# A change to a kernel

A Trainium2 kernel in raw Bass. Each change is traced through the code before it is run; then its result is given, and at the end why.

## The inputs

From the reference program:

~~~python
D_MODEL = 1024
BATCH = 1
SEQ = 256
DEPTH = 1
GRID_W = 64
CTX_LEN = 256
N_MIXERS = 2
N_HEADS = 16
HEAD_DIM = D_MODEL // N_HEADS
NA_MAX_ROWS = 8
NA_COLS = 16
POOL_SIZES = (2, 4, 8, 16)
N_POOL_GROUPS = len(POOL_SIZES)
POOL_GROUP_DIM = D_MODEL // N_POOL_GROUPS
N_EXPERTS = 32
TOP_K = 4
D_EXPERT = D_MODEL
SWIGLU_LIMIT = 7.0
SWIGLU_ALPHA = 1.702
RMS_EPS = 1e-6
N_ATTN_LAYERS = (DEPTH + N_MIXERS - 1) // N_MIXERS
N_POOL_LAYERS = DEPTH // N_MIXERS
kernel_name = 'hybrid_natten_pool_moe_dit'
_drawn_inputs = setup_inputs
def setup_inputs(seed: int = 0) -> dict:
    key = jax.random.key(seed)
    ks = jax.random.split(key, 20)
    f32 = jnp.float32
    D = D_MODEL
    nrm = lambda k, shape, s: jax.random.normal(k, shape, f32) * s
    return {
        'x': nrm(ks[0], (BATCH, SEQ, D), 1.0),
        'c': nrm(ks[1], (BATCH, D), 1.0),
        'ctx': nrm(ks[2], (BATCH, CTX_LEN, D), 1.0),
        'c_ctx': nrm(ks[3], (D,), 1.0),
        'ada_w': nrm(ks[4], (DEPTH, D, 6 * D), 0.5 * D ** -0.5),
        'ada_b': nrm(ks[5], (DEPTH, 6 * D), 0.02),
        'norm_g': 1.0 + nrm(ks[6], (DEPTH, 4, D), 0.05),
        'na_w_qkv': nrm(ks[7], (N_ATTN_LAYERS, D, 3 * D), D ** -0.5),
        'na_w_o': nrm(ks[8], (N_ATTN_LAYERS, D, D), D ** -0.5),
        'na_rpb': nrm(ks[9], (N_ATTN_LAYERS, N_HEADS, 2 * NA_MAX_ROWS - 1, 2 * NA_COLS - 1), 0.1),
        'pool_w': nrm(ks[10], (N_POOL_LAYERS, N_POOL_GROUPS, POOL_GROUP_DIM, POOL_GROUP_DIM), POOL_GROUP_DIM ** -0.5),
        'pool_b': nrm(ks[11], (N_POOL_LAYERS, N_POOL_GROUPS, POOL_GROUP_DIM), 0.02),
        'pool_scale': 1.0 + nrm(ks[12], (N_POOL_LAYERS, D), 0.1),
        'moe_w_router': nrm(ks[13], (DEPTH, D, N_EXPERTS), D ** -0.5),
        'moe_b_router': nrm(ks[14], (DEPTH, N_EXPERTS), 0.01),
        'moe_w_up': nrm(ks[15], (DEPTH, N_EXPERTS, D, 2 * D_EXPERT), D ** -0.5),
        'moe_b_up': nrm(ks[16], (DEPTH, N_EXPERTS, 2 * D_EXPERT), 0.02),
        'moe_w_down': nrm(ks[17], (DEPTH, N_EXPERTS, D_EXPERT, D), D_EXPERT ** -0.5),
        'moe_b_down': nrm(ks[18], (DEPTH, N_EXPERTS, D), 0.02),
    }
def setup_inputs(seed=0):
    import zlib
    import numpy as np
    out = dict(_drawn_inputs(seed))
    spreads = {}
    factors = {'na_rpb': 4.332, 'moe_b_up': 8.0, 'moe_b_down': 8.0, 'moe_b_router': 2.778}
    for name, (base, spread) in spreads.items():
        noise = np.random.default_rng([zlib.crc32(name.encode()), seed]).standard_normal(out[name].shape)
        drawn = base * np.exp(spread * noise) if base else spread * noise
        out[name] = __import__('jax').numpy.asarray(drawn.astype(out[name].dtype))
    for name, factor in factors.items():
        out[name] = (out[name] * factor).astype(out[name].dtype)
    return out
~~~

## The kernel

This version passes the check below. Parts that the changes do not touch are left out, as marked.

~~~python
from contextlib import ExitStack
import concourse.bass as bass
import numpy as np
from concourse import mybir
from concourse.alu_op_type import AluOpType as ALU
F32 = mybir.dt.float32
F32R = mybir.dt.float32r
BF16 = mybir.dt.bfloat16
I32 = mybir.dt.int32
ACT = mybir.ActivationFunctionType
AX = mybir.AxisListType
P = 128
D = 1024
TOK = 256
CTX = 256
KC = D // P
HEADS, HD = 16, 64
GRID_W, ROWS, WIN = 64, 4, 16
RPB_ROWS, RPB_COLS = 15, 31
E, TOPK = 32, 4
SLOTS = 64
TWICE = (6, 14, 22)
HALVES = (2, 4, 9, 11, 17, 19, 26, 28)
HALF_SLOTS = SLOTS // 2
SMALL_SHARE = TOK * TOPK * len(HALVES) // (E - 2)
MAX_EXTRA = SMALL_SHARE // (HALF_SLOTS + 1) + (TOK * TOPK - SMALL_SHARE) // (SLOTS + 1) + 1
SECOND = E - 1
FIXED_PLACES = E - 1
PLACE_OF = [p for p in range(FIXED_PLACES) for _ in range(2 if p in TWICE else 1)] + [FIXED_PLACES]
FIXED = len(PLACE_OF) - 1
NCOL = FIXED + 1 + MAX_EXTRA + 1
EPS = 1e-6
NEG = -1.0e30
NOT_A_LOGIT = -3.0e38
LIMIT, ALPHA = 7.0, 1.702
HALF = 512
RING = 12
ADA0, QK, VV, ADA1, ADA2, WO, EXP = 0, 8, 16, 20, 28, 36, 40
PER, UPS = 6, 4
BUFS = 9
BIAS_SLOTS, BIAS_ROWS = 10, 6
def build(nc, x, c, ctx_in, c_ctx, ada_w, ada_b, norm_g, w_qkv, w_o, rpb, w_router, b_router,
          w_up, b_up, w_down, b_down, out):
    with ExitStack() as st:
        def sb(name, shape, dt=F32):
            return st.enter_context(nc.sbuf_tensor(name, shape, dt))
        def also(name, shape):
            with nc.sbuf_tensor(name, shape, F32R) as tensor:
                return tensor
        def sem(name):
            return st.enter_context(nc.semaphore(name))
        pair = [st.enter_context(nc.psum_tensor(f"pair{i}", [P, 2, HALF], F32)) for i in range(4)]
        bank = [pair[i // 2][:, i % 2, :] for i in range(8)]
        ring_low = also("ring_low", [P, RING, 2048])
# ... lines 55 to 65 left out
        acc = hT_mem[:, 2048:4096].rearrange("p (t d) -> p t d", t=2)
# ... lines 67 to 81 left out
        y_high, y_low = v_round[:, 3072:3584], hT_low_mem[:, 512:1024]
# ... lines 83 to 89 left out
        tmp = v_mem[:, 0:2048].rearrange("p (t d) -> p t d", t=2)
        junk = v_mem[:, 2048:3072]
# ... lines 92 to 97 left out
        gate1, shift2, scale2, gate2 = mod
# ... lines 99 to 114 left out
        ident = sb("ident", [P, P])
        ones = sb("ones", [P, P])
        before = sb("before", [P, P])
# ... lines 118 to 154 left out
        gate_slot = sb("gate_slot", [P, 1])
        zeros = sb("zeros", [1, P + HALF], BF16)
        rank_col = sb("rank_col", [P, 2, NCOL])
        gate_col = sb("gate_col", [P, 2, NCOL])
        block_no = sb("block_no", [E, NCOL])
        whose_i = sb("whose_i", [1, NCOL], I32)
        total_i = sb("total_i", [1, 1], I32)
        turn = sb("turn", [E, NCOL])
        turn_rank = sb("turn_rank", [E, NCOL])
        middle, last_one, number = sb("middle", [E, 1]), sb("last_one", [E, 1]), sb("number", [E, 1])
        slot_in = [sem(f"slot_in{i}") for i in range(RING)]
        expert_in = [sem(f"expert_in{j}") for j in range(PER)]
        ring_free = sem("ring_free")
        split_step, x_split, ctx_high, ctx_split = sem("split_step"), sem("x_split"), sem("ctx_high"), sem("ctx_split")
        w_split, split_used = sem("w_split"), sem("split_used")
        in_g0, gcol_ready, cols_ready = sem("in_g0"), sem("gcol_ready"), sem("cols_ready")
        rowsT_done, mod_dve, mod_act = sem("rowsT_done"), sem("mod_dve"), sem("mod_act")
        in_c, in_adab, in_x, in_ctx = sem("in_c"), sem("in_adab"), sem("in_x"), sem("in_ctx")
        in_router, in_gain, in_res = sem("in_router"), sem("in_gain"), sem("in_res")
        in_bdown, in_bup, out_done = sem("in_bdown"), sem("in_bup"), sem("out_done")
        in_bias = [sem(f"in_bias{i}") for i in range(BIAS_SLOTS)]
        pool_step = sem("pool_step")
        consts = sem("consts")
        dve_step = sem("dve_step")
        adab_zero = sem("adab_zero")
# ... lines 180 to 199 left out
        tables_ready, rank_ready, bsel_ready, bup_split = sem("tables_ready"), sem("rank_ready"), sem("bsel_ready"), sem("bup_split")
# ... lines 201 to 209 left out
        part_done, acc_done = sem("part_done"), sem("acc_done")
        gated, fin_ready = sem("gated"), sem("fin_ready")
        def chunk_here(eng, n):
            eng.wait_ge(slot_in[n % RING], 16 * (n // RING + 1))
        def expert_chunk_here(eng, p, j):
            eng.wait_ge(expert_in[j], p * 16 + 16)
        def slot_of(n):
            return (n + 8) % RING
        def tiles(b):
            rows = HALF_SLOTS if isinstance(b, int) and b < FIXED and PLACE_OF[b] in HALVES else SLOTS
            return P // rows, rows, D * rows // P
        def expert_chunk(p, j):
            i = (PER * p + j) % BUFS
            if i == 0:
                return kT_mem[:, :]
            if i == 1:
                return tokens[:, :, :].rearrange("p a d -> p (a d)")
            if i == 8:
                return late[:, :]
            return ring[:, 2 * i - 4:2 * i - 2, :].rearrange("p s n -> p (s n)")
        def proj_here(eng, i):
            if i % 8 == 7:
                eng.wait_ge(split_used, i + 1)
            else:
                eng.wait_ge(proj_done, i + 1 - i // 8)
        def step_columns(s):
            what, k = s // KC, s % KC
            if what < 2:
                return slot_of(QK + k), slice(D * what, D * what + D)
            return slot_of(VV + k // 2), slice(D * (k % 2), D * (k % 2) + D)
        def token_rows(src):
            return src[0].rearrange("(t p) d -> p t d", p=P)
        def by_row(t):
            return t.rearrange("p (r c) -> p r c", c=GRID_W)
        def backwards(t):
            return by_row(t)[:, :, ::-1]
        def wchunk(n):
            return ring[:, slot_of(n), :]
        def wpair(n, i):
            return ring[:, slot_of(n + i // 2), D * (i % 2):D * (i % 2) + D]
        def load_bias(eng, h):
            s = h % BIAS_SLOTS
            for half in range(2):
                first = (h * RPB_ROWS + 5 - half) * RPB_COLS + 15 - (GRID_W - 1)
                src = bass.AP(rpb.tensor, first, [[1, GRID_W], [RPB_COLS, BIAS_ROWS], [1, GRID_W]])
                dst = bias[64 * half:64 * half + 64, s, :]
                eng.dma_start(dst.rearrange("p (i c) -> p i c", i=BIAS_ROWS), src).then_inc(in_bias[s], 16)
        def number_of_blocks(eng):
            eng.wait_ge(tables_ready, 1)
            return eng.value_load(total_i[0:1, 0:1], min_val=FIXED + 1, max_val=FIXED + 1 + MAX_EXTRA)
        LAST_BANKS = ((6, 7), (0, 1))
        TR_BANK = [2 + i % 6 for i in range(8)]
        BC1 = [(0, 0), (0, 1), (0, 2), (0, 3)]
        DUOS = HEADS
        MASK_AT = [5 + i for i in range(HEADS - BIAS_SLOTS)]
        BC_AT = [1, 3, 5, 7]
        ADA2_AT = 10
        block = st.enter_context(nc.Block())
        @block.sync
        def _(sp):
            ada_k = ada_w[0].rearrange("(k p) n -> k p n", p=P)
            qkv_k = w_qkv[0].rearrange("(k p) n -> k p n", p=P)
            v_2k = w_qkv[0].rearrange("(j k p) n -> j p k n", p=P, k=2)
            wo_2k = w_o[0].rearrange("(j k p) n -> j p k n", p=P, k=2)
            def source(n):
                if n < QK:
                    return ada_k[n - ADA0, :, 0:2048]
                if n < VV:
                    return qkv_k[n - QK, :, 0:2048]
                if n < ADA1:
                    return v_2k[n - VV, :, :, 2048:3072]
                if n < ADA2:
                    return ada_k[n - ADA1, :, 2048:4096]
                if n < WO:
                    return ada_k[n - ADA2, :, 4096:6144]
                return wo_2k[n - WO, :, :, :]
            def load(n):
                if n >= RING:
                    sp.wait_ge(ring_free, n - RING + 1)
                src = source(n)
                dst = wchunk(n)
                if len(src.shape) == 3:
                    dst = dst.rearrange("p (k n) -> p k n", k=2)
                sp.dma_start(dst, src).then_inc(slot_in[n % RING], 16)
            sp.dma_start(tokens[:, 0:2, :], token_rows(x)).then_inc(in_x, 16)
            for n in range(4):
                load(n)
            sp.dma_start(tokens[:, 2:4, :], token_rows(ctx_in)).then_inc(in_ctx, 16)
            for n in range(4, ADA1):
                load(n)
            sp.wait_ge(tr_done, 8)
            for h in range(BIAS_SLOTS):
                load_bias(sp, h)
            for n in range(ADA1, WO):
                load(n)
            for h in range(BIAS_SLOTS, HEADS):
                sp.wait_ge(bias_used, 2 * ((h - BIAS_SLOTS) // 2 + 1))
                load_bias(sp, h)
            for n in range(WO, EXP):
# ... lines 309 to 311 left out
            def load_chunk(e, j, p):
                src = (up_2k[bass.ds(e, 1), j] if j < UPS else down_4k[bass.ds(e, 1), j - UPS])
                sp.dma_start(expert_chunk(p, j), src.rearrange("a p n -> (a p) n")).then_inc(expert_in[j], 16)
            def load_expert(e, p, chunks=range(PER)):
                for j in chunks:
                    sp.wait_ge(ring_free, EXP + PER * p + j - BUFS + 1)
                    sp.wait_ge(expert_in[j], 16 * p)
                    load_chunk(e, j, p)
            sp.wait_ge(ring_free, ADA2 + 1)
            sp.dma_start(bup, b_up[0]).then_inc(in_bup, 16)
            for j in range(3, PER):
                sp.wait_ge(ring_free, ADA2 + 2 * (j - 2) + 2)
                load_chunk(0, j, 0)
            sp.wait_ge(s_done, DUOS)
            load_chunk(0, 0, 0)
            sp.wait_ge(bias_used, DUOS)
            load_chunk(0, 1, 0)
            sp.wait_ge(bup_split, 1)
            load_chunk(0, 2, 0)
            for j in range(2):
                sp.wait_ge(ring_free, WO + 2 * j + 2)
                sp.wait_ge(expert_in[j], 16)
                load_chunk(SECOND, j, 1)
            sp.wait_ge(h2_ready, 2)
            load_expert(SECOND, 1, range(2, PER))
            sp.wait_ge(tables_ready, 1)
            for p in range(2, FIXED_PLACES):
                b = PLACE_OF.index(p)
                load_expert(sp.value_load(whose_i[0:1, b:b + 1], min_val=0, max_val=E - 1), p)
            last_block = number_of_blocks(sp)
            with sp.Fori(FIXED, last_block) as b:
                e = sp.value_load(whose_i[0:1, bass.ds(b, 1)], min_val=0, max_val=E - 1)
                for j in range(PER):
                    sp.wait_ge(ring_free, b * PER + (EXP + PER * (FIXED_PLACES - FIXED - 1) + j + 1))
                    load_chunk(e, j, FIXED_PLACES)
            for t in range(2):
                for i in range(2):
                    h = slice(HALF * i, HALF * i + HALF)
                    sp.wait_ge(fin_ready, 2 * t + (i + 1))
                    sp.dma_start(out[0][P * t:P * t + P, h], tmp[:, t, h]).then_inc(out_done, 16)
            sp.wait_ge(out_done, 64)
        @block.gpsimd
        def _(pool):
            g = nc.gpsimd
            n = 0
            g.memset(ones[:, :], 1.0).then_inc(pool_step, 1)
            g.memset(ident[:, :], 0.0).then_inc(pool_step, 1)
            g.memset(zeros[:, :], 0.0)
            g.memset(neghalf[:, :], -0.5).then_inc(consts, 1)
            g.iota(slot_no[:, :, :], [[0, 2], [1, SLOTS]], base=1, channel_multiplier=0,
                   allow_small_or_imprecise_dtypes=True).then_inc(consts, 1)
            pool.wait_ge(pool_step, 2)
            for j in range(4):
                pool.wait_ge(consts, 2 + j)
                g.iota(pmod[32 * j:32 * j + 32, :], [[0, 1]], base=0, channel_multiplier=1,
                       allow_small_or_imprecise_dtypes=True).then_inc(consts, 1)
            pool.wait_ge(consts, 6)
            g.iota(block_no[:, :], [[1, NCOL]], base=0, channel_multiplier=0,
                   allow_small_or_imprecise_dtypes=True).then_inc(consts, 1)
            pool.wait_ge(consts, 7)
            g.affine_select(out=ident[:, :], in_=ident[:, :], compare_op=ALU.not_equal, fill=1.0, base=0,
# ... lines 373 to 375 left out
            def powers(k, cols):
                pool.wait_ge(ms_ready, k + 1)
                g.tensor_tensor(rstd[:, k, 0:cols], ms[:, k, 0:cols], neghalf[:, 0:1].to_broadcast([P, cols]),
                                ALU.pow).then_inc(rstd_ready, 1)
# ... lines 380 to 385 left out
            for j in range(2):
                pool.wait_ge(pool_step, 2 + j)
                g.iota(qcol[64 * j:64 * j + 64, :], [[0, 1]], base=GRID_W - 1, channel_multiplier=-1,
                       allow_small_or_imprecise_dtypes=True).then_inc(pool_step, 1)
            pool.wait_ge(pool_step, 4)
            g.iota(wmask[:, :], [[1, GRID_W]], base=0, channel_multiplier=0,
                   allow_small_or_imprecise_dtypes=True).then_inc(pool_step, 1)
            pool.wait_ge(pool_step, 5)
            g.tensor_scalar(qcol[:, :], qcol[:, :], -float(WIN // 2), 0.0, ALU.add, ALU.max).then_inc(pool_step, 1)
# ... lines 395 to 408 left out
            def gain_row(i):
                if i == 1:
                    pool.wait_ge(split_used, 24)
                else:
                    pool.wait_ge(bc_dve, 2 * i - 2)
                pool.dma_start(gain, norm_g[0][i:i + 1, :].to_broadcast([P, D])).then_inc(in_gain, 16)
            def mask_bias(h):
                s = h % BIAS_SLOTS
                pool.wait_ge(in_bias[s], 32 * (h // BIAS_SLOTS + 1))
                rows8 = bias[:, s, :].rearrange("p (i c) -> p i c", c=GRID_W)
                g.tensor_tensor(rows8, rows8, wmask[:, :].unsqueeze(1).to_broadcast([P, BIAS_ROWS, GRID_W]),
                                ALU.add).then_inc(bias_ready, 1)
# ... lines 421 to 438 left out
        def _(sc):
# ... lines 440 to 478 left out
            def take_shift2(i):
                sc.wait_ge(bc_done, 2 + i + 1)
                s.activation(shift2[:, HALF * i:HALF * i + HALF], bank[7][:, :], ACT.Copy).then_inc(bc_act, 1)
            def softmax_exp(m):
                sc.wait_ge(max_ready, m + 1)
                if m >= 2:
                    sc.wait_ge(pT_done, m - 1)
                for j in range(2):
                    s.activation(probs[2 * (m % 2) + j], pair[m % 2][:, j, :], ACT.Exp, bias=nmax[:, m % 2, j:j + 1],
                                 accum_out=psum_p[:, m % 2, j:j + 1]).then_inc(exp_ready, 1)
            def take_probsT(m):
                sc.wait_ge(pT_done, m + 1)
                if m >= 2:
                    sc.wait_ge(o_done, m - 1)
                a = 2 * (m % 2)
                s.activation(probsT[:, a:a + 2, :, :].rearrange("p u k t -> p (u k t)"),
                             pair[2][:, :, :].rearrange("p u c -> p (u c)"), ACT.Copy).then_inc(pT_ready, 1)
            def turn_rows(g, first_row):
                sc.wait_ge(rows_ready, g + 1)
                for j in range(2):
                    row = first_row + 32 * j
                    k = KC * (g - 1) + 4 * j
                    sc.dma_start(ada_rows[k:k + 4, :], adab[row:row + 1, g, :].rearrange("a (m p) -> a m p", p=P)).then_inc(in_rows, 16)
# ... lines 502 to 512 left out
            def take_exp_gate(t):
                sc.wait_ge(exp_gate_in, t + 1)
                s.activation(small[:, 8 + t, :], small[:, t, :], ACT.Exp, bias=nmax[:, 0, t:t + 1]).then_inc(exp_gate, 1)
            def take_x1T(t, half):
                i = 2 * t + half
                sc.wait_ge(x1T_done, i + 1)
                s.activation(x1T[:, 4 * half:4 * half + 4, P * t:P * t + P], bank[i][:, :].rearrange("p (k t) -> p k t", k=4),
                             ACT.Copy).then_inc(x1T_ready, 1)
            def take_part_logit(t):
                sc.wait_ge(part_logit_done, t + 1)
                s.activation(part_logit[:, t, :], bank[4 + 2 * t][:, 0:P], ACT.Copy).then_inc(part_logit_ready, 1)
# ... lines 524 to 526 left out
            for t in range(2):
                if t == 1:
                    sc.wait_ge(ssq_ready, 7)
                for i in range(2):
                    if (t, i) != (1, 1):
                        sc.wait_ge(wo_done, 2 * t + i + 1)
                    else:
                        sc.wait_ge(ring_free, EXP)
                    s.activation(junk[:, HALF * i:HALF * i + HALF], bank[4 + 2 * t + i][:, :], ACT.Square,
                                 accum_out=ssq2[:, t, i:i + 1]).then_inc(ssq_ready, 1)
# ... lines 537 to 541 left out
                sc.wait_ge(ssq_ready, 6 + 3 * t)
                s.activation(junk, x1[:, t, :], ACT.Square, accum_out=ssq3[:, t:t + 1]).then_inc(ssq_ready, 1)
            for half in range(2):
                take_x1T(1, half)
# ... lines 546 to 548 left out
            def take_xe(b):
                sc.wait_ge(gather_done, b + 1)
                s.activation(xe, bank[3][:, :], ACT.Copy).then_inc(xe_ready, 1)
            def take_xT(b):
                sc.wait_ge(xeT_done, b + 1)
                s.activation(xT, bank[3][:, :].rearrange("p (j s) -> p j s", j=4), ACT.Copy).then_inc(xT_ready, 1)
# ... lines 555 to 559 left out
            s.activation(rT, bank[7][0:E, 0:TOK], ACT.Copy).then_inc(rT_ready, 1)
            def block_step(b, is_first=False):
                sc.wait_ge(combT_done, b + 1)
                if not is_first:
                    sc.wait_ge(combT_ready, b)
                    sc.wait_ge(y_split, b)
                s.activation(comb_gates, bank[4][:, 0:TOK], ACT.Copy, accum_out=gate_slot[:, :]).then_inc(slot_gates, 1)
                sc.wait_ge(glu_ready, b + 1)
                s.activation(sig, glu, ACT.Sigmoid, scale=ALPHA).then_inc(sig_ready, 1)
                take_xe(b + 1)
                sc.wait_ge(aT_high, b + 1)
                s.activation(aT[:, 2:4, :], bank[4][:, 0:TOK].rearrange("p (j s) -> p j s", j=2),
                             ACT.Copy).then_inc(aT_act, 1)
                take_xT(b + 1)
                sc.wait_ge(y_done, b + 1)
                sc.wait_ge(slot_gates, b + 1)
                if not is_first:
                    sc.wait_ge(part_done, b * 4 + 4)
                s.activation(y_high, bank[2][:, :], ACT.Copy, scale=gate_slot[:, 0:1]).then_inc(y_ready, 1)
            block_step(0, is_first=True)
            last_block = number_of_blocks(sc)
            with sc.Fori(1, last_block) as b:
                block_step(b)
            for t in range(2):
                sc.wait_ge(acc_done, last_block * 4 + (2 * t + 2))
                sc.wait_ge(ssq_ready, 10 + t)
                s.activation(junk, acc[:, t, :], ACT.Square,
                             accum_out=ssq4[:, t:t + 1]).then_inc(ssq_ready, 1)
        @block.vector
        def _(ve):
            d = nc.vector
            steps = [0]
            def step(ins):
                ins.then_inc(dve_step, 1)
                steps[0] += 1
                ve.wait_ge(dve_step, steps[0])
            d.memset(adab[:, :, :], 0.0).then_inc(adab_zero, 1)
            d.memset(condT[:, :, :], 0.0).then_inc(cond_ready, 1)
            ve.wait_ge(c_sig, 1)
# ... lines 599 to 627 left out
            def mean_squares(k, src, cols):
                d.tensor_scalar(ms[:, k, 0:cols], src, 1.0 / D, EPS, ALU.mult, ALU.add).then_inc(ms_ready, 1)
            for part in range(2):
                ve.wait_ge(ssq_ready, 2 * part + 2)
                mean_squares(part, ssq[:, 2 * part:2 * part + 2], 2)
                ve.wait_ge(rstd_ready, part + 1)
                for t in range(2 * part, 2 * part + 2):
                    d.tensor_scalar(tokens[:, t, :], tokens[:, t, :], rstd[:, part, t % 2:t % 2 + 1], None,
                                    ALU.mult).then_inc(mod_ready, 1)
            def take_rows(g):
                ve.wait_ge(ring_free, (ADA0, ADA1, ADA2)[g] + KC)
                if g == 0:
                    ve.wait_ge(in_adab, 32)
                else:
                    ve.wait_ge(rowsT_done if g == 1 else bc_done, (1, 4)[g - 1])
                b = (0, 7, 7)[g]
                rows = adab[:, g, :]
                d.tensor_tensor(rows, bank[b][:, :], rows, ALU.add).then_inc(rows_ready, 1)
# ... lines 646 to 655 left out
            def modulate_even(part, chunks=range(0, KC, 2)):
                for k in chunks:
                    h = hT[:, k, TOK * part:TOK * part + TOK]
                    d.tensor_scalar(h, h, scol[:, k % 4, k // 4, part:part + 1], hcol[:, k % 4, k // 4, part:part + 1],
                                    ALU.mult, ALU.add).then_inc(mod_dve, 1)
            def split_x(j):
                ve.wait_ge(mod_dve, j + 1)
                ve.wait_ge(mod_act, j + 1)
                h = hT[:, 2 * j:2 * j + 2, 0:TOK]
                step(d.tensor_copy(h_high[j][:, :, 0:TOK], h))
                d.tensor_tensor(hT_low[:, 2 * j:2 * j + 2, 0:TOK], h, h_high[j][:, :, 0:TOK], ALU.subtract).then_inc(x_split, 1)
            def high_ctx(j):
                ve.wait_ge(mod_dve, 4 + j + 1)
                ve.wait_ge(mod_act, 4 + j + 1)
                d.tensor_copy(h_high[j][:, :, TOK:2 * TOK], hT[:, 2 * j:2 * j + 2, TOK:2 * TOK]).then_inc(ctx_high, 1)
            def split_weights(s):
                if s < 8:
                    chunk_here(ve, QK + s)
                elif s >= 16 and s % 2 == 0:
                    chunk_here(ve, VV + (s - 16) // 2)
                if s >= 2:
                    ve.wait_ge(split_used, s - 1)
                slot, cols = step_columns(s)
                w = ring[:, slot, cols]
                step(d.tensor_copy(w_high[s % 2], w))
                d.tensor_tensor(ring_low[:, slot, cols], w, w_high[s % 2], ALU.subtract).then_inc(w_split, 1)
            def take_projections(what):
                for i in range(8 * what + 1, 8 * what + 8, 2):
                    proj_here(ve, i)
                    if what == 0:
                        d.tensor_scalar(by_row(qT[:, i, :]), backwards(bank[i % 8][:, 0:TOK]), HD ** -0.5, None, ALU.mult).then_inc(proj_dve, 1)
                    elif what == 1:
                        d.tensor_copy(kT[:, i - 8, :], bank[i % 8][:, :]).then_inc(proj_dve, 1)
                    else:
                        d.tensor_copy(v[:, (i - 16) // 2, HALF:D], bank[i % 8][:, :]).then_inc(proj_dve, 1)
# ... lines 691 to 711 left out
            def make_gate1(i):
                ve.wait_ge(in_gain, 16)
                ve.wait_ge(bc_done, i + 1)
                h = slice(HALF * i, HALF * i + HALF)
                d.tensor_tensor(gate1[:, h], bank[7][:, :], gain[:, h], ALU.mult).then_inc(bc_dve, 1)
            def scores(m):
                p, t = m // 2, m % 2
                ve.wait_ge(s_done, m + 1)
                if t == 0:
                    ve.wait_ge(bias_ready, 2 * p + 2)
                sl, b0 = pair[m % 2][:, :, 0:256], 2 * p % BIAS_SLOTS
                d.tensor_tensor(sl, sl, bias[:, b0:b0 + 2, 2 * GRID_W * (1 - t):2 * GRID_W * (1 - t) + 256], ALU.add).then_inc(bias_used, 1)
                ve.wait_ge(bias_used, m + 1)
                if m >= 2:
                    ve.wait_ge(exp_ready, 2 * m - 2)
                d.tensor_reduce(nmax[:, m % 2, :], pair[m % 2][:, :, :], AX.X, ALU.max, negate=True).then_inc(max_ready, 1)
            def invert(m):
                ve.wait_ge(exp_ready, 2 * m + 2)
                if m >= 2:
                    ve.wait_ge(prob_ready, 2 * m - 2)
                d.reciprocal(rinv[:, m % 2, :], psum_p[:, m % 2, :]).then_inc(sum_inv, 1)
            def take_o(p):
                ve.wait_ge(o_done, 2 * p + 2)
                d.tensor_copy(by_row(oT[:, p, :]), backwards(bank[6][:, 0:TOK])).then_inc(o_ready, 1)
# ... lines 736 to 750 left out
            def scale_router():
                ve.wait_ge(in_router, 32)
                ve.wait_ge(colsT_done, 1)
                d.tensor_copy(shift2_col, bank[7][:, 0:KC])
                step(d.scalar_tensor_tensor(scale2_col, bank[7][:, KC:2 * KC], 1.0, gcol[:, KC:2 * KC], ALU.add, ALU.mult))
                d.tensor_tensor(wr2, wr[:, :, :], scale2_col.unsqueeze(2).to_broadcast([P, KC, E]), ALU.mult).then_inc(wr_ready, 1)
                step(d.tensor_tensor(wr_shift, wr[:, :, :], shift2_col.unsqueeze(2).to_broadcast([P, KC, E]), ALU.mult))
                d.tensor_scalar(ident4, slot_no[:, 0, 0:E], pmod[:, 0:1], 1.0, ALU.subtract, ALU.is_equal)
                d.tensor_reduce(wr_sum, wr_shift.rearrange("p k e -> p e k"), AX.X, ALU.add).then_inc(wr_ready, 1)
# ... lines 760 to 779 left out
            def choose(t):
                ve.wait_ge(logit_done, t + 1)
                ve.wait_ge(logit0_ready, 1)
                step(d.scalar_tensor_tensor(logit[:, t, :], bank[5 + 2 * t][:, 0:E], rstd[:, 3 + 2 * t, 0:1], logit0,
                                            ALU.mult, ALU.add))
                step(d.max(top[:, t, 0:8], logit[:, t, :]))
                d.tensor_scalar(nmax[:, 0, t:t + 1], top[:, t, 0:1], -1.0, None, ALU.mult).then_inc(exp_gate_in, 1)
                step(d.memset(top[:, t, TOPK:8], NOT_A_LOGIT))
                step(d.match_replace(rest[:, t, :], top[:, t, 0:8], logit[:, t, :], NOT_A_LOGIT))
                d.tensor_tensor(mask[:, t, :], rest[:, t, :], logit[:, t, :], ALU.not_equal).then_inc(mask_ready, 1)
# ... lines 790 to 819 left out
            def make_pick(ranks, b):
                for t in range(2):
                    ins = d.tensor_scalar(pick[:, t, :], slot_no[:, 0, :], ranks[:, t, bass.ds(b, 1)], None, ALU.is_equal)
                ins.then_inc(pick_ready, 1)
            def make_comb(ranks, gates, b):
                for t in range(2):
                    ins = d.tensor_scalar(comb[:, t, :, :], slot_no[:, :, :], ranks[:, t, bass.ds(b, 1)],
                                          gates[:, t, bass.ds(b, 1)], ALU.is_equal, ALU.mult)
                ins.then_inc(comb_ready, 1)
            def make_bsel(b):
                d.tensor_copy(bsel, owner3[:, bass.ds(b, 1)].to_broadcast([3 * E, SLOTS])).then_inc(bsel_ready, 1)
# ... lines 831 to 888 left out
            ins = d.tensor_copy(gate_col[:, :, :], bank[5][:, 2 * NCOL:4 * NCOL].rearrange("p (t b) -> p t b", t=2))
            ins.then_inc(tables_ready, 1)
            ve.wait_ge(tables_ready, 1)
            def add_part(t, b, is_first=False, banks=(6, 7)):
                ve.wait_ge(part_done, b * 4 + (2 * t + 2))
                for n in range(2):
                    dst = acc[:, t, HALF * n:HALF * n + HALF]
                    if is_first:
                        d.tensor_copy(dst, bank[banks[n]][:, :]).then_inc(acc_done, 1 + (4 if (t, n) == (0, 0) else 0))
                    else:
                        d.tensor_tensor(dst, dst, bank[banks[n]][:, :], ALU.add).then_inc(acc_done, 1)
            def block_step(b, is_first=False, is_second=False):
                ve.wait_ge(gather_done, b + 1)
                make_pick(rank_col, b + 1)
                if not (is_first or is_second):
                    ve.wait_ge(acc_done, b * 4)
                if not is_first:
                    add_part(0, b, is_second)
                    add_part(1, b, is_second)
                ve.wait_ge(slot_gates, b + 1)
                d.tensor_scalar(combT, comb_gates.rearrange("p (t s) -> p t s", t=2), 0.0, None, ALU.is_gt).then_inc(combT_ready, 1)
                ve.wait_ge(glu_done, b + 1)
                d.tensor_scalar(glu, bank[0][:, :], LIMIT, None, ALU.min).then_inc(glu_ready, 1)
                ve.wait_ge(glu_ready, b + 1)
                ve.wait_ge(sig_ready, b + 1)
                d.tensor_tensor(glu, glu, sig, ALU.mult).then_inc(pre_ready, 1)
                ve.wait_ge(lin_done, b + 1)
                d.tensor_scalar(lin, bank[1][:, :], LIMIT, -LIMIT, ALU.min, ALU.max).then_inc(lin_ready, 1)
                ve.wait_ge(pre_ready, b + 1)
                ve.wait_ge(lin_ready, b + 1)
                d.scalar_tensor_tensor(act, lin, 1.0, glu, ALU.add, ALU.mult).then_inc(act_ready, 1)
                ve.wait_ge(aT_low, b + 1)
                d.tensor_copy(aT[:, 0:2, :], bank[5][:, 0:TOK].rearrange("p (j s) -> p j s", j=2)).then_inc(aT_dve, 1)
                make_bsel(b + 1)
                make_comb(rank_col, gate_col, b + 1)
                ve.wait_ge(y_ready, b + 1)
                d.scalar_tensor_tensor(y_low, bank[2][:, :], gate_slot[:, 0:1], y_high, ALU.mult, ALU.subtract).then_inc(y_split, 1)
            block_step(0, is_first=True)
            block_step(1, is_second=True)
            last_block = number_of_blocks(ve)
            with ve.Fori(2, last_block) as b:
                block_step(b)
            ve.wait_ge(acc_done, last_block * 4)
            def gate_rows(t):
                ve.wait_ge(acc_done, last_block * 4 + (2 * t + 2))
                d.tensor_tensor(tmp[:, t, :], acc[:, t, :], gate2[:, :], ALU.mult).then_inc(gated, 1)
            def last_mean(t):
                ve.wait_ge(ssq_ready, 11 + t)
                mean_squares(6 + t, ssq4[:, t:t + 1], 1)
            def finish(t):
                ve.wait_ge(gated, t + 1)
                ve.wait_ge(rstd_ready, 7 + t)
                for i in range(2):
                    h = slice(HALF * i, HALF * i + HALF)
                    d.scalar_tensor_tensor(tmp[:, t, h], tmp[:, t, h], rstd[:, 6 + t, 0:1], x1[:, t, h],
                                           ALU.mult, ALU.add).then_inc(fin_ready, 1)
            add_part(0, last_block, banks=LAST_BANKS[0])
            add_part(1, last_block, banks=LAST_BANKS[1])
            last_mean(0)
            gate_rows(0)
            last_mean(1)
            finish(0)
            gate_rows(1)
            finish(1)
        @block.tensor
        def _(pe):
            mm, tr = nc.tensor.matmul, nc.tensor.transpose
            pe.wait_ge(consts, 9)
            pe.wait_ge(c_silu, 1)
            pe.wait_ge(in_g0, 32)
            tr(bank[1][:, 2 * KC:4 * KC], grow, ident[0:2 * KC, 0:2 * KC])
            tr(bank[1][:, 0:2 * KC], csig, ident[0:2 * KC, 0:2 * KC]).then_inc(c_T, 1)
            pe.wait_ge(cond_ready, 2)
            def idle_products(dst, count):
                for _ in range(count):
                    mm(dst[:, 0:P], ident[:, :], ident[:, :], start=True, stop=True)
            def transpose_tokens(i):
                t, k0 = i // 2, 4 * (i % 2)
                pe.wait_ge(mod_ready, t + 1)
                if i >= 6:
                    pe.wait_ge(tr_act, i - 5)
                for j in range(4):
                    last = tr(bank[TR_BANK[i]][:, P * j:P * j + P], tokens[:, t, P * (k0 + j):P * (k0 + j) + P], ident[:, :])
                last.then_inc(tr_done, 1)
            def ada(g, b):
                for k in range(KC):
                    n = (ADA0, ADA1, ADA2)[g] + k
                    chunk_here(pe, n)
                    for j in range(4):
                        last = mm(bank[b][32 * j:32 * j + 32, :], condT[:, k, :], wchunk(n)[:, HALF * j:HALF * j + HALF],
                                  start=k == 0, stop=k == KC - 1)
                    last.then_inc(ring_free, 1)
                    if g == 0:
                        for i in {3: (0, 1), 4: (2, 3), 6: (4, 5), 7: (6, 7)}.get(k, ()):
                            transpose_tokens(i)
            def broadcast(g, jobs, banks):
                for (r, j), b in zip(jobs, banks):
                    mm(bank[b][:, :], sel[32 * j:32 * j + 32, r, :], adab[32 * j:32 * j + 32, g, :],
                       start=True, stop=True).then_inc(bc_done, 1)
            ada(0, 0)
            pe.wait_ge(rows_ready, 1)
# ... lines 990 to 1022 left out
            def score(m):
                p, t = m // 2, m % 2
                if m >= 2:
                    pe.wait_ge(exp_ready, 2 * m - 2)
                for j in range(2):
                    p0 = HD * j
                    last = mm(pair[m % 2][:, j, :], qT[p0:p0 + HD, p, P * t:P * t + P], kT[p0:p0 + HD, p, :],
                              start=True, stop=True)
                last.then_inc(s_done, 1)
            def transpose_probs(m):
                pe.wait_ge(prob_ready, 2 * m + 2)
                if m >= 1:
                    pe.wait_ge(pT_ready, m)
                for j in range(2):
                    for kc in range(4):
                        last = tr(pair[2][:, j, P * kc:P * kc + P], probs[2 * (m % 2) + j][:, P * kc:P * kc + P], ident[:, :])
                last.then_inc(pT_done, 1)
            def mix(m):
                p, t = m // 2, m % 2
                pe.wait_ge(pT_ready, m + 1)
                if t == 0 and p >= 1:
                    pe.wait_ge(o_ready, p)
                for kc in range(4):
                    for j in range(2):
                        h = 2 * p + j
                        last = mm(bank[6][HD * j:HD * j + HD, P * t:P * t + P], v[:, kc, HD * h:HD * h + HD],
                                  probsT[:, 2 * (m % 2) + j, kc, :], start=kc == 0, stop=kc == 3)
                last.then_inc(o_done, 1)
# ... lines 1051 to 1127 left out
            pe.wait_ge(mask_ready, 2)
            mm(bank[0][:, E:2 * E], before[:, :], mask[:, 1, :], start=False, stop=True).then_inc(rank_done, 1)
            idle_products(bank[4], 3)
            pe.wait_ge(h2_ready, 2)
            def gather(b, frees=False):
                parts, rows, cols = tiles(b)
                pe.wait_ge(pick_ready, b + 1)
                for t in range(2):
                    for n in range(parts):
                        last = mm(bank[3][rows * n:rows * n + rows, 0:cols], pick[:, t, 0:rows], h2[:, t, cols * n:cols * n + cols],
                                  start=t == 0, stop=t == 1)
                        if (t, n) == (0, 0) and frees:
                            last.then_inc(ring_free, 1)
                last.then_inc(gather_done, 1)
            def transpose_xe(b):
                pe.wait_ge(xe_ready, b + 1)
                for j in range(KC // tiles(b)[0]):
                    c0 = 2 * P * (j // 2) + j % 2
                    last = tr(bank[3][:, P * j:P * j + P], xe[:, c0:c0 + 2 * P - 1:2], ident[:, :])
                last.then_inc(xeT_done, 1)
# ... lines 1148 to 1162 left out
            mm(bank[6][0:E, 8:10], before[0:E, 0:E], classes, start=True, stop=True)
            mm(bank[6][0:E, 10:12], ones[0:E, 0:E], classes, start=True, stop=True).then_inc(heavy_counted, 1)
            def count_extra():
                pe.wait_ge(over_ready, 1)
                mm(bank[6][0:E, 12:13], before[0:E, 0:E], over, start=True, stop=True).then_inc(first_done, 1)
            def make_tables():
                pe.wait_ge(owner_ready, 1)
                pe.wait_ge(rT_ready, 1)
                mm(bank[6][0:1, 64:64 + NCOL], pmod[0:E, 0:1], owner, start=True, stop=True)
                mm(bank[6][0:1, 128:129], over, ones[0:E, 0:1], start=True, stop=True)
                for t in range(2):
                    mm(bank[5][:, NCOL * t:NCOL * t + NCOL], rT[:, P * t:P * t + P], owner, start=True, stop=False)
                    mm(bank[5][:, NCOL * t:NCOL * t + NCOL], ones[0:E, :], base, start=False, stop=True)
                for t in range(2):
                    last = mm(bank[5][:, NCOL * (2 + t):NCOL * (3 + t)], gT[:, P * t:P * t + P], owner, start=True, stop=True)
                last.then_inc(tables_done, 1)
            def combine(t, b, banks=(6, 7)):
                is_start = isinstance(b, int) and b == 1
                if banks == (6, 7) and not (is_start and t == 0):
                    pe.wait_ge(acc_done, b * 4 + 2 * t)
                if is_start:
                    pe.wait_ge(in_bdown, 16)
                    pe.wait_ge(tables_ready, 1)
                    for n in range(2):
                        mm(bank[banks[n]][:, :], gT[:, P * t:P * t + P], bdown[:, HALF * n:HALF * n + HALF],
                           start=True, stop=False)
                for part in (y_high, y_low):
                    for n in range(2):
                        last = mm(bank[banks[n]][:, :], combT[64 * n:64 * n + 64, t, :], part[64 * n:64 * n + 64, :],
                                  start=part is y_high and not is_start, stop=part is y_low)
                        if part is y_low:
                            last.then_inc(part_done, 1 + (4 if is_start and (t, n) == (0, 0) else 0))
            def nothing(start):
                return mm(bank[2][:, :], zeros[:, 0:P], zeros[:, P:P + HALF], start=start, stop=not start)
            def block_step(b, p, is_first=False, is_again=False, is_last=True):
                parts, rows, cols = tiles(b)
                def up_out(half, n):
                    out_ = bank[half][rows * n:rows * n + rows, 0:cols]
                    return out_ if parts == 2 else out_.rearrange("p (c j) -> p c j", j=2)
                def up_columns(w, half, n):
                    c0 = D * half + HALF * (n if parts == 2 else n // 2)
                    if parts == 2:
                        return w[:, c0:c0 + HALF]
                    return w[:, c0:c0 + HALF].rearrange("p (c u j) -> p u c j", u=2, j=2)[:, n % 2, :, :]
                def up(half, k):
                    w = expert_chunk(p, k // 2)[:, 2 * D * (k % 2):2 * D * (k % 2) + 2 * D]
                    per = KC // parts
                    r0 = rows * (k // per)
                    for n in range(parts):
                        last = mm(up_out(half, n), xT[:, k % per, r0:r0 + rows], up_columns(w, half, n),
                                  start=is_first and k == 0, stop=k == KC - 1)
                    return last
                def add_bias(half):
                    for n in range(parts):
                        ins = mm(up_out(half, n), bsel[:, 0:rows], up_columns(bup_parts, half, n),
                                 start=not is_first, stop=False)
                        if (half, n) == (0, 0) and not (is_first or is_again):
                            ins.then_inc(ring_free, 1)
                def chunk_arrived(j):
                    if not is_again:
                        expert_chunk_here(pe, place_no, j)
                def up_chunk(j):
                    chunk_arrived(j)
                    for k in (2 * j, 2 * j + 1):
                        up(0, k)
                        last = up(1, k)
                    if is_last:
                        last.then_inc(ring_free, 1)
                place_no = p if is_fixed(b) else b + (FIXED_PLACES - FIXED)
                if not is_first:
# ... lines 1233 to 1276 left out
                    for j in range(2):
                        last = tr(bank[4][:, P * j:P * j + P], act[:, 2 + j:HALF:4], ident[:, :])
                    last.then_inc(aT_high, 1)
                transpose_xe(b + 1)
                pe.wait_ge(aT_dve, b + 1)
                pe.wait_ge(aT_act, b + 1)
                if parts > 2:
                    nothing(start=True)
                for k in range(KC):
                    half, j = k // 4, k % 4
                    if j == 0:
                        chunk_arrived(UPS + half)
                    w = expert_chunk(p, UPS + half)[:, D * j:D * j + D]
                    per = KC // parts
                    r0 = rows * (k // per)
                    for n in range(parts):
                        c0 = cols * n % HALF
                        last = mm(bank[2][rows * n:rows * n + rows, c0:c0 + cols], aT[:, k % per, r0:r0 + rows],
                                  w[:, cols * n:cols * n + cols], start=k == 0 and parts == 2, stop=k == KC - 1 and parts == 2)
                    if k == 3 and is_last:
                        last.then_inc(ring_free, 1)
                if parts > 2:
                    last = nothing(start=False)
                last.then_inc(y_done, 1)
            def is_fixed(b):
                return isinstance(b, int)
            pe.wait_ge(bup_split, 1)
            for b in range(FIXED):
                p = PLACE_OF[b]
                block_step(b, p, is_first=b == 0, is_again=b > 0 and PLACE_OF[b - 1] == p, is_last=PLACE_OF[b + 1] != p)
            last_block = number_of_blocks(pe)
            with pe.Fori(FIXED, last_block) as b:
                block_step(b, FIXED_PLACES)
            pe.wait_ge(y_split, last_block)
            pe.wait_ge(combT_ready, last_block)
            combine(0, last_block, LAST_BANKS[0])
            combine(1, last_block, LAST_BANKS[1])
_INS = ["x", "c", "ctx", "c_ctx", "ada_w", "ada_b", "norm_g", "na_w_qkv", "na_w_o", "na_rpb", "moe_w_router",
        "moe_b_router", "moe_w_up", "moe_b_up", "moe_w_down", "moe_b_down"]
def kernel(**inputs):
    import concourse.bacc as bacc
    from concourse.bass_utils import run_bass_kernel_spmd
    nc = bacc.Bacc("TRN2", target_bir_lowering=False, num_devices=1, dynamic_dma_scratch_size=4096)
    arrays, args = {}, []
    for name in _INS:
        a = np.ascontiguousarray(inputs[name])
        arrays[f"in_{name}"] = a
        args.append(nc.dram_tensor(f"in_{name}", a.shape, mybir.dt.from_np(a.dtype), kind="ExternalInput").ap())
    args.append(nc.dram_tensor("out_x", (1, TOK, D), F32, kind="ExternalOutput").ap())
# ... lines 1326 to 1329 left out
~~~

## The check

Each version is built for the chip and then run in the instruction-level simulator with its race detector on. The run must end, and the outputs must be finite and agree with the reference within bounds. A version can fail by a data race, a semaphore race, a deadlock, NaN or inf, wrong values, a read of memory that it has not written, or a refusal by the build. The simulator fills memory that was never written with NaN and refuses most reads of bytes that still belong to an earlier tile. The race detector takes semaphore waits and drains, with what follows from them, as order. Queue order serves between TensorE's matmuls and transposes, except in the row-tile case below; on another engine it does not order a compute instruction's write after an earlier compute instruction's read, whatever the distance. It also counts as data races, when nothing orders them, two engines on one PSUM bank and 32-partition quadrant, reads included; two matmuls from different row tiles of one tiling mode into one bank and quadrant; and two Pool instructions in which different Q7 cores both read or both write the same 16 partitions, the cores being counted from each operand's start partition. A wait on an engine's compute instruction covers its earlier compute instructions. Most reads of SBUF or PSUM bytes last written under another tensor's name are refused, padding included.

## Change 1, to the kernel above

~~~diff
--- before.py
+++ after.py
@@ -39,6 +39,7 @@
 PER, UPS = 6, 4
 BUFS = 9
 BIAS_SLOTS, BIAS_ROWS = 10, 6
+SUMS_AT = 5
 def build(nc, x, c, ctx_in, c_ctx, ada_w, ada_b, norm_g, w_qkv, w_o, rpb, w_router, b_router,
           w_up, b_up, w_down, b_down, out):
     with ExitStack() as st:
@@ -164,6 +165,7 @@
         middle, last_one, number = sb("middle", [E, 1]), sb("last_one", [E, 1]), sb("number", [E, 1])
         slot_in = [sem(f"slot_in{i}") for i in range(RING)]
         expert_in = [sem(f"expert_in{j}") for j in range(PER)]
+        last_in = sem("last_in")
         ring_free = sem("ring_free")
         split_step, x_split, ctx_high, ctx_split = sem("split_step"), sem("x_split"), sem("ctx_high"), sem("ctx_split")
         w_split, split_used = sem("w_split"), sem("split_used")
@@ -258,6 +260,7 @@
             eng.wait_ge(tables_ready, 1)
             return eng.value_load(total_i[0:1, 0:1], min_val=FIXED + 1, max_val=FIXED + 1 + MAX_EXTRA)
         LAST_BANKS = ((6, 7), (0, 1))
+        carried_rows = pair[3][:, :, :].rearrange("p a n -> p (a n)")
         TR_BANK = [2 + i % 6 for i in range(8)]
         BC1 = [(0, 0), (0, 1), (0, 2), (0, 3)]
         DUOS = HEADS
@@ -341,9 +344,14 @@
             last_block = number_of_blocks(sp)
             with sp.Fori(FIXED, last_block) as b:
                 e = sp.value_load(whose_i[0:1, bass.ds(b, 1)], min_val=0, max_val=E - 1)
-                for j in range(PER):
+                for j in range(PER - 1):
                     sp.wait_ge(ring_free, b * PER + (EXP + PER * (FIXED_PLACES - FIXED - 1) + j + 1))
                     load_chunk(e, j, FIXED_PLACES)
+                sp.wait_ge(ring_free, b * PER + (EXP + PER * (FIXED_PLACES - FIXED - 1) + PER))
+                for half, landed in enumerate((expert_in[PER - 1], last_in)):
+                    n = slice(2 * D * half, 2 * D * half + 2 * D)
+                    rows = down_4k[bass.ds(e, 1), 1].rearrange("a p n -> (a p) n")
+                    sp.dma_start(expert_chunk(FIXED_PLACES, PER - 1)[:, n], rows[:, n]).then_inc(landed, 16)
             for t in range(2):
                 for i in range(2):
                     h = slice(HALF * i, HALF * i + HALF)
@@ -581,9 +589,12 @@
             with sc.Fori(1, last_block) as b:
                 block_step(b)
             for t in range(2):
-                sc.wait_ge(acc_done, last_block * 4 + (2 * t + 2))
+                if t == 0:
+                    sc.wait_ge(part_done, last_block * 4 + 6)
+                else:
+                    sc.wait_ge(acc_done, last_block * 4 + 2)
                 sc.wait_ge(ssq_ready, 10 + t)
-                s.activation(junk, acc[:, t, :], ACT.Square,
+                s.activation(junk, carried_rows if t == 0 else acc[:, t, :], ACT.Square,
                              accum_out=ssq4[:, t:t + 1]).then_inc(ssq_ready, 1)
         @block.vector
         def _(ve):
@@ -930,8 +941,12 @@
                 block_step(b)
             ve.wait_ge(acc_done, last_block * 4)
             def gate_rows(t):
-                ve.wait_ge(acc_done, last_block * 4 + (2 * t + 2))
-                d.tensor_tensor(tmp[:, t, :], acc[:, t, :], gate2[:, :], ALU.mult).then_inc(gated, 1)
+                if t == 0:
+                    ve.wait_ge(part_done, last_block * 4 + 6)
+                else:
+                    ve.wait_ge(acc_done, last_block * 4 + 2)
+                rows = carried_rows if t == 0 else acc[:, t, :]
+                d.tensor_tensor(tmp[:, t, :], rows, gate2[:, :], ALU.mult).then_inc(gated, 1)
             def last_mean(t):
                 ve.wait_ge(ssq_ready, 11 + t)
                 mean_squares(6 + t, ssq4[:, t:t + 1], 1)
@@ -942,7 +957,6 @@
                     h = slice(HALF * i, HALF * i + HALF)
                     d.scalar_tensor_tensor(tmp[:, t, h], tmp[:, t, h], rstd[:, 6 + t, 0:1], x1[:, t, h],
                                            ALU.mult, ALU.add).then_inc(fin_ready, 1)
-            add_part(0, last_block, banks=LAST_BANKS[0])
             add_part(1, last_block, banks=LAST_BANKS[1])
             last_mean(0)
             gate_rows(0)
@@ -1176,20 +1190,26 @@
                 for t in range(2):
                     last = mm(bank[5][:, NCOL * (2 + t):NCOL * (3 + t)], gT[:, P * t:P * t + P], owner, start=True, stop=True)
                 last.then_inc(tables_done, 1)
-            def combine(t, b, banks=(6, 7)):
+            def carry(t, banks):
+                for n in range(2):
+                    mm(bank[banks[n]][:, :], ident[:, :], acc[:, t, HALF * n:HALF * n + HALF], start=True, stop=False)
+            def combine(t, b, banks=(6, 7), carried=False):
                 is_start = isinstance(b, int) and b == 1
-                if banks == (6, 7) and not (is_start and t == 0):
+                if not carried and banks == (6, 7) and not (is_start and t == 0):
                     pe.wait_ge(acc_done, b * 4 + 2 * t)
+                has_biases = isinstance(b, int) and b == SUMS_AT
                 if is_start:
+                    pe.wait_ge(tables_ready, 1)
+                if has_biases:
                     pe.wait_ge(in_bdown, 16)
-                    pe.wait_ge(tables_ready, 1)
                     for n in range(2):
                         mm(bank[banks[n]][:, :], gT[:, P * t:P * t + P], bdown[:, HALF * n:HALF * n + HALF],
                            start=True, stop=False)
+                opened = has_biases or carried
                 for part in (y_high, y_low):
                     for n in range(2):
                         last = mm(bank[banks[n]][:, :], combT[64 * n:64 * n + 64, t, :], part[64 * n:64 * n + 64, :],
-                                  start=part is y_high and not is_start, stop=part is y_low)
+                                  start=part is y_high and not opened, stop=part is y_low)
                         if part is y_low:
                             last.then_inc(part_done, 1 + (4 if is_start and (t, n) == (0, 0) else 0))
             def nothing(start):
@@ -1286,6 +1306,8 @@
                     half, j = k // 4, k % 4
                     if j == 0:
                         chunk_arrived(UPS + half)
+                    if k == KC - 2 and not is_fixed(b):
+                        pe.wait_ge(last_in, b * 16 + 16 * (1 - FIXED))
                     w = expert_chunk(p, UPS + half)[:, D * j:D * j + D]
                     per = KC // parts
                     r0 = rows * (k // per)
@@ -1307,9 +1329,11 @@
             last_block = number_of_blocks(pe)
             with pe.Fori(FIXED, last_block) as b:
                 block_step(b, FIXED_PLACES)
+            pe.wait_ge(acc_done, last_block * 4 + 0)
+            carry(0, LAST_BANKS[0])
             pe.wait_ge(y_split, last_block)
             pe.wait_ge(combT_ready, last_block)
-            combine(0, last_block, LAST_BANKS[0])
+            combine(0, last_block, LAST_BANKS[0], carried=True)
             combine(1, last_block, LAST_BANKS[1])
 _INS = ["x", "c", "ctx", "c_ctx", "ada_w", "ada_b", "norm_g", "na_w_qkv", "na_w_o", "na_rpb", "moe_w_router",
         "moe_b_router", "moe_w_up", "moe_b_up", "moe_w_down", "moe_b_down"]
~~~

### Trace

1. The hunks, in order.
- `SUMS_AT = 5` is a new constant.
- `last_in` is a new semaphore.
- `carried_rows` is a [128, 1024] view of `pair[3]`, which is banks 6 and 7.
- SP, dynamic loop: chunk 5 is loaded by two DMAs, columns 0:2048 onto `expert_in[5]` and columns 2048:4096 onto `last_in`.
- ACT tail: t=0 waits `part_done` and reads `carried_rows`; t=1 waits `acc_done` at `last_block*4 + 2`.
- DVE tail: `gate_rows` gets the same waits and sources, and `add_part(0, last_block, ...)` is removed.
- PE: `carry` is new. `combine` gains `carried`, and the bias products move from b=1 to b=5.
- PE down products: a wait on `last_in` at k=6 in dynamic blocks.
- PE tail: a wait on `acc_done`, then `carry(0, (6, 7))`, then `combine(0, ..., carried=True)`.

2. Split load, addresses. `expert_chunk(31, 5)` has i = (186+5) % 9 = 2, so `ring[:, 0:2, :]` viewed as 4096 columns. The products use `w = expert_chunk(...)[:, D*j:D*j+D]`: k=4,5 read 0:2048 and k=6,7 read 2048:4096. k=4 follows `chunk_arrived(5)`, and k=6 follows the new wait. Each half is read after its own semaphore.

3. Split load, counts. FIXED = 34 (31 places plus 3 repeated ones). At b=34 the wait is 34\*16 + 16\*(1-34) = 16; at b=35 it is 32; at the last b it is 16\*(b-33). One increment of 16 is given per trip, so the counts agree. Could trip 35's DMA raise `last_in` before PE has passed its wait for 16? SP waits `ring_free` at `b*PER + (EXP + PER*(31-34-1) + PER)`. For b=34 that is EXP+186, all 31 places released. For b=35 it is EXP+192, whose last release is the first `add_bias` matmul of block 35, issued by PE after block 34's k=6 wait. The same release orders the overwrite after the reads. Each semaphore has one DMA in flight, as the Trainium skill's DMA page demands.

4. Moved biases. `in_bdown` is now waited on at b=5 before `bdown` is read; `gT` is ordered by `tables_ready`, still waited on at b=1. At b=1 `opened` is false, so y_high starts both banks. At b=5 the bias products start them and y_high and y_low add. The bank wait at b=5, t=0 is `acc_done` >= 20; after block 4 the count is 4\*4+4 = 20, so DVE has finished with banks 6 and 7. Is `bdown` or `gT` overwritten between blocks 1 and 5? Their declarations are left out. All nine chunk buffers were already assigned by places 0 and 1 (indices 0..8), and the printed lines show no new buffer entering after block 1. Each token's sum gets the biases once.

5. Carry. `acc_done` rises 5+1+1+1 = 8 in block 1 and 4 in each later block, so after block LB-1 it is 4\*LB (LB is `last_block`). `pe.wait_ge(acc_done, last_block * 4 + 0)` therefore means that DVE has added everything into `acc` and no longer reads banks 6 and 7. `carry` writes ident.T @ acc with start=True over 512 columns and 128 partitions, setting the written bits. The y products then run with start=False and accumulate, as the PSUM page of the Trainium skill describes. The operands are `ident` (F32) and `acc` in `hT_mem`, whose declaration is left out; `acc` is written and read through that same tensor. TensorE reads SBUF and writes PSUM, which is legal.

6. Skipped wait in `combine` with carried=True: it was `acc_done` at 4\*LB, now held before `carry`. `combine(1, last_block, (0, 1))` had no such wait before either. Its banks 0 and 1 were last read by DVE for `glu` and `lin` of the final block, ahead of that block's `y_split`, which PE waits on.

7. Count of `part_done`, which now gates the t=0 tail. The only printed increment is `last.then_inc(part_done, 1 + (4 if is_start and (t, n) == (0, 0) else 0))`, given for y_low only, so 2 per `combine` call.
- b=1, t=0: 5+1 = 6. `add_part(0, 1)` waits 1\*4+2 = 6.
- b=1, t=1: 8. `add_part(1, 1)` waits 8.
- b=5: 22, then 24, against waits of 22 and 24.
- b=LB-1: 4\*LB.
- Tail, `combine(0, ...)`: 4\*LB+2.
- Tail, `combine(1, ...)`: 4\*LB+4. This is the last statement on PE.
With LB=35 the values are 140 before the tail, then 142 and 144.

8. Is 4\*LB+6 ever reached? ACT executes `sc.wait_ge(part_done, last_block * 4 + 6)`, which is 146 for LB=35, while the final value is 144. Could the extra 4 of the first block supply the difference? It is already inside the counts above; without it b=1, t=0 would end at 2 and `add_part(0, 1)` would never pass. Could the left-out part of `block_step` raise `part_done`? The printed waits `b*4 + (2*t + 2)` on DVE and `b * 4 + 4` on ACT match the printed increments exactly in each block. A hidden surplus would let those waits pass before the matmuls they guard, in a version that passes. Nothing printed supplies two more.

9. Consequence. ACT stops at t=0 before its `junk` Square, so `ssq_ready` stays at 10 and does not reach 11. DVE completes `add_part(1, last_block, banks=(0, 1))` (part_done 4\*LB+4, acc_done to 4\*LB+2), then `last_mean(0)` waits `ssq_ready` >= 11 for ever. `gate_rows(0)`, with the same unreachable 4\*LB+6, comes after. `fin_ready` is never raised, and SP hangs on `sp.wait_ge(fin_ready, 1)`.

10. Remaining places. The t=1 waits on `acc_done` at 4\*LB+2 fit, since only two tail increments remain. ACT and DVE would both read banks 6 and 7, but `last_mean(0)` puts the DVE read after the ACT read. The `gain`, `gate2` and `x1` uses are unchanged.

11. Weighing. The split load, the moved biases and the carry close by count. The wait for 4\*LB+6 on a semaphore that ends at 4\*LB+4 fails on every schedule, and no earlier race or refusal was found in the printed lines. The residual doubt is the unseen dtype of `hT_mem` and the left-out lines. The forecast is that the run reaches the tail and hangs there.

Verdict before the run: it deadlocks (chance of passing: 4 in 100).

### Result

The version deadlocked.

~~~text
DeadlockException: Deadlock detected!
simulate(): machine quiescent with 8 timeline(s) still parked — deadlock:
  The program has branches, so an instruction said to be still to come may never run.
  Core 0: ACT is stuck at I-2215 (EventSemaphore, just before kernel.py:597): part_done (Sem242) is 144 and must be >= 146. Everything found on this core that adds to it has run; PE I-8058 (Matmult, kernel.py:1211) is the last in program order.
  Core 0: SP is stuck at I-1760 (DMACopy, kernel.py:359): fin_ready (Sem245) is 0 and must be >= 1. DVE I-2956 (TensorScalarPtr, kernel.py:958) would add 1, but comes 5 instructions after I-2947, where DVE is stuck; 3 more instructions would add to it.
  Core 0: PE is stuck at I-8067 (EventSemaphore, just after kernel.py:1211): barrier_Pool_Activation_PE_DVE_SP_release (Sem97) is 0 and must be >= 1. PL I-8074 (EventSemaphore) would add 4, but comes 5 instructions after I-1920, where PL is stuck.
  Core 0: DVE is stuck at I-2947 (TensorScalarPtr, kernel.py:640): ssq_ready (Sem164) is 10 and must be >= 11. ACT I-2216 (Activation, kernel.py:597) would add 1, but comes 1 instruction after I-2215, where ACT is stuck; 1 more instruction would add to it.
  Core 0: PL is stuck at I-1920 (TensorTensor, kernel.py:386): ms_ready (Sem165) is 6 and must be >= 7. DVE I-2947 (TensorScalarPtr, kernel.py:640) would add 1, but DVE is stuck at it; 1 more instruction would add to it.
~~~

## Trying a fix

Steps 7 and 8 found this fault: ACT's 146 is 35*4+6, and `part_done` ends at 144. The carried rows of t=0 are complete at `last_block * 4 + 2` = 142, so both new waits, ACT's and DVE's in `gate_rows`, must ask for that.

~~~diff
--- before.py
+++ after.py
@@ -591,5 +591,5 @@
             for t in range(2):
                 if t == 0:
-                    sc.wait_ge(part_done, last_block * 4 + 6)
+                    sc.wait_ge(part_done, last_block * 4 + 2)
                 else:
                     sc.wait_ge(acc_done, last_block * 4 + 2)
@@ -943,5 +943,5 @@
             def gate_rows(t):
                 if t == 0:
-                    ve.wait_ge(part_done, last_block * 4 + 6)
+                    ve.wait_ge(part_done, last_block * 4 + 2)
                 else:
                     ve.wait_ge(acc_done, last_block * 4 + 2)
~~~

The count 142 arrives with the last y_low product into banks 6 and 7, after `carry` and all of `combine(0)`. PE then writes only banks 0 and 1, and DVE reads banks 6 and 7 only after ACT raises `ssq_ready` to 11. The t=1 counts already fit. The remaining risk is in what the hang hid: the values from the moved biases and the carry, whose operand declarations are left out. It seems small. Chance of passing: 90 in 100.

The patched version passed the check.

The run confirms that both waits at `last_block * 4 + 2` let the tail finish with values within bounds; the patched version was not run on a chip. The patch cures the fault and gives up no part of the change. "must ask for that" is too strong: a wait for 144 would also pass, only after `combine(1, ...)`. DVE's wait adds no order, since `add_part(1, last_block, ...)` has already waited for 144. The moved biases, the carry and the split load were not tested alone.

## Why change 1 failed

A chip would hang too; the Trainium skill's page on debugging hangs lists unsatisfiable semaphore waits as a cause of hangs. Before the change the t=0 waits were on `acc_done` at `last_block * 4 + 2`, and the two increments of `add_part(0, last_block, ...)`, which the change removed, supplied that count.

The trace in hindsight. The verdict of a deadlock was right. Step 8 decided it, on the counts of step 7, and both hold; step 9's chain matches the message as well.

Step 7 assumed two `combine` calls in each block from b=1 on, although those calls are in left-out lines; the final 144 supports it. Step 8's doubt about a hidden surplus in `part_done` is settled by the same number. Steps 4 and 5 rested on unseen declarations of `bdown`, `gT` and `hT_mem`. The patched version keeps the moved biases, the carry and the split load and passes, so the check raises nothing against them.

To carry over. When a wait moves from one semaphore to another, add up every increment of the new semaphore to its final value, counting any first-block extra only once, and compare the wait with both the value after the guarded product and that final value.
